# A change to a kernel

A Trainium2 kernel in Tile. Each change is traced through the code before it is run; then its result is given, and at the end why.

## The inputs

From the reference program:

~~~python
D_MODEL = 2048
BATCH = 1
SEQ = 256
DEPTH = 2
CHUNK = 64
EPS = 1e-6
D_POOL = D_MODEL // 2
POOL_WINDOWS = (2, 4, 8, 16)
N_POOL_GROUPS = len(POOL_WINDOWS)
POOL_GROUP = D_POOL // N_POOL_GROUPS
D_CONV = D_MODEL // 2
CONV_K = 31
D_AB_IN = D_POOL + 2 * D_CONV
D_SHORT = D_MODEL
SHORT_K = 3
D_FF = 4 * D_MODEL
N_EVEN = (DEPTH + 1) // 2
N_ODD = DEPTH // 2
DEPTH_2 = 1
N_ATT_HEADS = 8
HEAD_DIM = 128
ATT_WIDTH = N_ATT_HEADS * HEAD_DIM
MOBA_BLOCK = 256
MOBA_TOPK = 3
Q_CHUNK = 128
N_SGU_GROUPS = 8
SGU_GROUP_DIM = 128
SGU_WIDTH = N_SGU_GROUPS * SGU_GROUP_DIM
SGU_CHUNK = 128
IN_SPLITS = (ATT_WIDTH, ATT_WIDTH, ATT_WIDTH, ATT_WIDTH,
             SGU_WIDTH, SGU_WIDTH, SGU_WIDTH,
             D_MODEL, D_MODEL)
IN_WIDTH = 4 * ATT_WIDTH + 3 * SGU_WIDTH + 2 * D_MODEL
NEG_INF = -1e30
_drawn_inputs = setup_inputs
def setup_inputs(seed=0):
    out = dict(first_inputs(seed))
    for name, value in second_inputs(seed + 1).items():
        if name != "x":
            out[name + "_2"] = value
    return out
def setup_inputs(seed=0):
    import zlib
    import numpy as np
    out = dict(_drawn_inputs(seed))
    spreads = {}
    factors = {'ffn_pre_g': 2.84,
     'ffn_post_g': 3.299,
     'conv_ln_g': 4.443,
     'conv_ln_b': 5.141,
     'norm_g_2': 8.0,
     'q_norm_g_2': 30.011,
     'k_norm_g_2': 30.722,
     'sgu_norm_g_2': 27.69,
     'b_spatial_2': 5.959}
    for name, (base, spread) in spreads.items():
        noise = np.random.default_rng([zlib.crc32(name.encode()), seed]).standard_normal(out[name].shape)
        drawn = base * np.exp(spread * noise) if base else spread * noise
        out[name] = __import__('jax').numpy.asarray(drawn.astype(out[name].dtype))
    for name, factor in factors.items():
        out[name] = (out[name] * factor).astype(out[name].dtype)
    return out
~~~

## The kernel

This version passes the check below. Parts that the changes do not touch are left out, as marked.

~~~python
from collections import deque
import numpy as np
import concourse.bacc as bacc
import concourse.bass as bass
import concourse.tile as tile
from concourse import mybir
from concourse.bass_utils import run_bass_kernel_spmd
F32 = mybir.dt.float32
F32R = mybir.dt.float32r
AF = mybir.ActivationFunctionType
ALU = mybir.AluOpType
AX = mybir.AxisListType
P = 128
S = 256
D = 2048
KT = D // P
HALF = 1024
EPS = 1e-6
TAPS = 31
NB = 6
NRAW = 4
VG_FIRST = 12
VG_RAW = 3
NTMP = 10
WINDOWS = (2, 4, 8, 16)
NEG = -1e30
def stream():
    out = []
    def fm(arr, units, grouped=False):
        if grouped:
            out.extend(("g4", arr, tuple(units[:4]), i) for i in range(8))
            units = units[4:]
        for u in units:
            out.extend(("fm", arr, u, h) for h in range(2))
    def ffn(l):
        def f1(c):
            fm(f"w1_{l}", [c * 8 + i for i in range(8)], grouped=(c == 0))
        def f2(c):
            out.extend(("w2", f"w2_{l}", c, d) for d in range(16))
        f1(0)
        for c in range(1, 8):
            f1(c)
            f2(c - 1)
        f2(7)
    vg = [8 + b * 8 + j for j in range(8) for b in range(2)]
    fm("ab_in", vg[:VG_FIRST], grouped=True)
    out.extend(("raw", "ab_u", blk, i) for blk in range(2) for i in range(8))
    fm("ab_in", vg[VG_FIRST:16 - VG_RAW])
    out.extend(("raw", "ab_in", u, h) for u in vg[16 - VG_RAW:] for h in range(2))
    out.extend(("pool", "pool", 0, h) for h in range(2))
    for h in range(2):
        out.extend(("fm", "ab_out", d, h) for d in range(16))
    ffn(0)
    fm("sc_in", [b * 16 + j for j in range(16) for b in (1, 2, 0)], grouped=True)
    fm("sc_out", list(range(16)), grouped=True)
    ffn(1)
    for blk in (0, 2, 1, 3, 4, 5, 10, 11):
        out.extend(("as", "in2", blk, i) for i in range(8))
    fm("in2", [32 + j for j in range(8)])
    fm("in2", [24 + j for j in range(8)])
    fm("in2", [48 + j for j in range(8)])
    for d in range(16):
        fm("in2", [56 + d, 72 + d])
        out.extend([("fm1", "pa", d, 0), ("fm1", "pb", d, 0)])
    fm("out2", list(range(16)), grouped=True)
    return out
VEC = {}
def _vec(name, n):
    VEC[name] = (sum(v[1] for v in VEC.values()), n)
# ... lines 70 to 73 left out
NV = sum(v[1] for v in VEC.values())
class Body:
    def __init__(self, tc, aps):
        self.tc, self.nc, self.a = tc, tc.nc, aps
        self.seq = stream()
        self.n = len(self.seq)
        self.cur = self.prepped = self.loaded = 0
        self.raws, self.halves = {}, {}
        self.pending, self.late, self.waiting = [], [], []
        self.hooks, self.bg = deque(), deque()
        self.hold = False
        self.rate = 1
    def dma(self, upto):
        live = [j for j in self.halves if j >= self.cur and self.seq[j][0] == "raw"]
        while self.loaded < min(upto, self.n, min(live + [self.n]) + NRAW):
            t = self.rawp.tile([P, HALF], F32, name="raw", tag="raw")
            for o in range(0, HALF, HALF if self.loaded else HALF // 2):
                sl = slice(o, o + (HALF if self.loaded else HALF // 2))
                self.nc.sync.dma_start(t[:, sl], self.a["w"][self.loaded][:, sl])
            self.raws[self.loaded] = t
            self.loaded += 1
    def prep(self, upto):
        while self.prepped < min(upto, self.n):
            j = self.prepped
            self.dma(j + 1)
            if j not in self.raws:
                break
            raw = self.raws.pop(j)
            self.prepped += 1
            if self.seq[j][0] == "raw":
# ... lines 104 to 106 left out
            h = self.hp.tile([P, HALF], F32R, name="wh", tag="wh")
            l = self.hp.tile([P, HALF], F32R, name="wl", tag="wl")
# ... lines 109 to 113 left out
            if self.cur:
                self.dma(self.prepped + NRAW)
    def flush(self):
        todo, self.pending = self.pending, []
        for f in todo:
            rest = f()
            if callable(rest):
                self.waiting.append(rest)
        if not self.hold:
            todo, self.waiting = self.waiting, []
            for f in todo:
                f()
    def run_late(self):
        todo, self.late = self.late, []
        for f in todo:
            f()
    def take(self, key, n=1):
        for i in range(n):
            assert self.seq[self.cur + i][0] == key[0] and self.seq[self.cur + i][1] == key[1], (
                key, self.seq[self.cur + i])
        if self.hooks:
            self.hooks.popleft()()
        self.flush()
        self.prep(self.cur + NB)
        self.run_late()
        budget = n * self.rate
        while self.bg and budget > 0:
            budget -= self.bg.popleft()() or 0
        got = [self.halves.pop(self.cur + i) for i in range(n)]
        self.cur += n
        return got
    def mm(self, ps, wt, i, xs, k, first, last, wide=True):
        h, l = wt[0][:, i * P:(i + 1) * P], wt[1][:, i * P:(i + 1) * P]
        te = self.nc.tensor
        if wide:
            te.matmul(ps[:, 0:512], h, xs[:, k, 0:512], start=first, stop=False)
            te.matmul(ps[:, 256:512], l, xs[:, k, 0:256], start=False, stop=last)
        else:
            te.matmul(ps[:, 0:256], h, xs[:, k, 0:256], start=first, stop=False)
            te.matmul(ps[:, 0:256], h, xs[:, k, 256:512], start=False, stop=False)
            te.matmul(ps[:, 0:256], l, xs[:, k, 0:256], start=False, stop=last)
    def bank(self, name="ps"):
        return self.psp.tile([P, 512], F32, name=name, tag="ps")
    def unit(self, key, xs, evac, wide=True, nh=2, k0=0):
        got = self.take(key, nh)
        ps = self.bank()
        n = nh * 8
        for k in range(n):
            if key[0] == "raw":
                self.nc.tensor.matmul(ps[:, 0:256], got[k // 8][:, k % 8 * P:(k % 8 + 1) * P], xs[:, k0 + k],
                                      start=k == 0, stop=k == n - 1)
            else:
                self.mm(ps, got[k // 8], k % 8, xs, k0 + k, k == 0, k == n - 1, wide)
        self.pending.append(lambda: evac(ps))
    def group(self, key, fill, evacs, wide=True, first=None):
        xs = self.xs
        if first:
            for k in range(0, KT, 2):
                self.nc.sync.dma_start(self.x[:, k:k + 2], self.a["x"][:, k:k + 2])
                fill(k)
                fill(k + 1)
                if k < 2 * NB:
                    self.prep(k // 2 + 1)
                if k == 6:
                    self.load_consts()
                for e in range(2 if k else 0):
                    first(k - 2 + e)
        ps = [self.bank() for _ in range(4)]
        for i in range(8):
            h, l = self.take(("g4", key[1]))[0]
            for e in range(2):
                k = 2 * i + e
                if not first:
                    fill(k)
                for u in range(4):
                    o = (e * 4 + u) * P
                    self.mm(ps[u], (h[:, o:o + P], l[:, o:o + P]), 0, xs, k, k == 0, k == KT - 1, wide)
            if first and i == 5:
                first(KT)
        for u in range(4):
            self.pending.append(lambda u=u: evacs[u](ps[u]))
    def as_group(self, key, evac, fill=None):
        xs = self.xs
        ps = [self.bank() for _ in range(2)]
        te = self.nc.tensor
        for i in range(8):
            h, l = self.take(key)[0]
            for e in range(2):
                k = 2 * i + e
                if fill:
                    fill(k)
                wh, wl = h[:, e * 512:(e + 1) * 512], l[:, e * 512:(e + 1) * 512]
                for b in range(2):
                    xh = xs[:, k, b * P:(b + 1) * P]
                    xl = xs[:, k, 256 + b * P:256 + (b + 1) * P]
                    te.matmul(ps[b], xh, wh, start=k == 0, stop=False)
                    te.matmul(ps[b], xh, wl, start=False, stop=False)
                    te.matmul(ps[b], xl, wh, start=False, stop=k == KT - 1)
        self.pending.append(lambda: evac(ps))
    def raw_group(self, key, xf, evac):
        ps = [self.bank() for _ in range(2)]
        for i in range(8):
            w = self.take(key)[0]
            for e in range(2):
                k = 2 * i + e
                for b in range(2):
                    self.nc.tensor.matmul(ps[b], xf[:, k, b * P:(b + 1) * P], w[:, e * 512:(e + 1) * 512],
                                          start=k == 0, stop=k == KT - 1)
        self.pending.append(lambda: evac(ps))
    def tmp(self, name="tmp", w=S):
        return self.tp.tile([P, w], F32, name=name, tag="tmp")
    def small(self, n, name="sm"):
        return self.sp.tile([P, n], F32, name=name, tag=f"sm{n}", bufs={1: 2, 2: 14, 8: 16, 16: 6}[n])
    def v(self, name, i, n=1):
        o = VEC[name][0]
        return self.vec[:, o + i:o + i + n]
    def add_halves(self, out, ps):
        t = self.tmp("half")
        self.nc.scalar.activation(t, ps[:, 0:256], AF.Copy)
        self.nc.vector.tensor_tensor(out, ps[:, 256:512], t, ALU.add)
    def split(self, hi, lo, src):
        self.nc.scalar.activation(hi, src, AF.Copy)
        self.late.append(lambda: self.nc.vector.tensor_tensor(lo, src, hi.bitcast(F32), ALU.subtract))
    def stat(self, acc, src, k):
        if k == 0:
            self.nc.scalar.activation(acc, src, AF.Square)
        else:
            q = self.tmp("sq")
            self.nc.scalar.activation(q, src, AF.Square)
            self.nc.vector.tensor_tensor(acc, acc, q, ALU.add)
    def token_sums(self, tiles):
        ps = self.bank("ssq")
        n = len(tiles)
        for i, t in enumerate(tiles):
            for b in range(2):
                self.nc.tensor.matmul(ps[:, b:b + 1], t[:, b * P:(b + 1) * P], self.cst["ones"][:, 0:1],
                                      start=i == 0 and b == 0, stop=i == n - 1 and b == 1)
        return ps[:, 0:2]
    def rsqrt0(self, ssq, n, w):
        ve = self.nc.vector
        a, t, y = self.small(w), self.small(w), self.small(w)
        ve.tensor_scalar(a, ssq, 1.0 / n, EPS, ALU.mult, ALU.add)
        self.nc.scalar.activation(t, a, AF.Sqrt)
        ve.tensor_scalar(a, a, -0.5, None, ALU.mult)
        ve.reciprocal(y, t)
        return y, a
    def newton(self, y, a, out, w):
        ve = self.nc.vector
        u = self.small(w)
        if w == 2:
            for b in range(2):
                ve.tensor_scalar(u[:, b:b + 1], a[:, b:b + 1], y[:, b:b + 1], y[:, b:b + 1], ALU.mult, ALU.mult)
        else:
            ve.tensor_tensor(u, y, y, ALU.mult)
            ve.tensor_tensor(u, u, a, ALU.mult)
        ve.scalar_tensor_tensor(out, u, 1.5, y, ALU.add, ALU.mult)
        return out
    def rsqrt(self, ssq, n, w, out=None):
        y, a = self.rsqrt0(ssq, n, w)
        return self.newton(y, a, self.small(w) if out is None else out, w)
    def rsqrt_bcast(self, ssq, n, fold=None):
        nc, ve = self.nc, self.nc.vector
        if fold is not None:
            f2, s2 = self.small(2), self.small(2)
            ve.tensor_tensor(f2, fold, fold, ALU.mult)
            ve.tensor_tensor(s2, ssq, f2, ALU.mult)
            ssq = s2
        y, a = self.rsqrt0(ssq, n, 2)
        y0 = y
        if fold is not None:
            y0 = self.small(2)
            ve.tensor_tensor(y0, y, fold, ALU.mult)
        dg = self.dgp.tile([P, 512], F32R, name="dg", tag="dg")
        ps = self.bank("bc")
        for b in range(2):
            nc.scalar.activation(dg[:, b * P:(b + 1) * P], self.cst["ident"], AF.Copy, scale=y0[:, b:b + 1])
        nc.tensor.matmul(ps[:, 0:256], self.ones_r, dg[:, 0:256], start=True, stop=False)
        out = self.newton(y, a, self.small(2), 2)
        if fold is not None:
            y1 = self.small(2)
            ve.tensor_tensor(y1, out, fold, ALU.mult)
            out = y1
        for b in range(2):
            ve.scalar_tensor_tensor(dg[:, 256 + b * P:384 + b * P], self.cst["ident"], out[:, b:b + 1],
                                    dg[:, b * P:(b + 1) * P].bitcast(F32), ALU.mult, ALU.subtract)
        nc.tensor.matmul(ps[:, 0:256], self.ones_r, dg[:, 256:512], start=False, stop=True)
        return ps[:, 0:256]
    def bcast(self, col):
        dg = self.tmp("diag")
        for b in range(2):
            self.nc.vector.tensor_scalar(dg[:, b * P:(b + 1) * P], self.cst["ident"], col[:, b:b + 1], None, ALU.mult)
        ps = self.bank("bc")
        self.nc.tensor.matmul(ps[:, 0:256], self.cst["ones"], dg, start=True, stop=True)
        return ps[:, 0:256]
    def warm(self, func):
        d = self.small(1, "warm")
        self.nc.scalar.activation(d, self.one, func)
    def fill_plain(self, g):
        def fill(k):
            hi, lo = self.xs[:, k, 0:256], self.xs[:, k, 256:512]
            self.nc.scalar.activation(hi, self.x[:, k], AF.Copy, scale=g[:, k:k + 1])
            self.nc.vector.scalar_tensor_tensor(lo, self.x[:, k], g[:, k:k + 1], hi.bitcast(F32),
                                                ALU.mult, ALU.subtract)
        return fill
    def fill_post(self, rps, g):
        m, plain = self.m, self.fill_plain(g)
        def fill(k):
            t = self.tmp("upd")
            self.nc.vector.tensor_tensor(t, m[:, k], rps, ALU.mult)
            self.nc.vector.tensor_tensor(self.x[:, k], self.x[:, k], t, ALU.add)
            plain(k)
        return fill
    def prenorm_hooks(self, gap=1):
        acc = self.accp.tile([P, S], F32, name="acc", tag="acc")
        self.hold = True
        def h0():
            for k in range(KT):
                self.stat(acc, self.x[:, k], k)
        def h1():
            ssq = self.token_sums([acc])
            self.rsqrt(ssq, D, 2, out=self.rcol)
        def h2():
            ps = self.bcast(self.rcol)
            self.nc.scalar.activation(self.rbc, ps, AF.Copy)
            self.hold = False
        nop = [lambda: None] * gap
        self.hooks.extend([h0] + nop + [h1] + nop + [h2])
    def m_stat(self, d, g):
        m, gain = self.m, lambda: self.nc.scalar.activation(m[:, d], m[:, d], AF.Copy, scale=g[:, d:d + 1])
        if d == 0:
            self.acc = self.accp.tile([P, S], F32, name="acc", tag="acc")
            self.nc.scalar.activation(self.acc, m[:, d], AF.Square)
            gain()
            return
        q = self.tmp("sq")
        self.nc.scalar.activation(q, m[:, d], AF.Square)
        gain()
        if d == KT - 1:
            self.sq_last = q
            return
        self.late.append(lambda: self.nc.vector.tensor_tensor(self.acc, self.acc, q, ALU.add))
        if d == KT - 3:
            self.warm(AF.Sqrt)
    def end_phase(self, fold=None):
        self.flush()
        self.run_late()
        return self.rsqrt_bcast(self.token_sums([self.acc, self.sq_last]), D, fold)
    def mixer0(self):
        nc, tc, xs, m = self.nc, self.tc, self.xs, self.m
        ve, sc, te = nc.vector, nc.scalar, nc.tensor
        with tc.tile_pool(name="l0", bufs=1) as p, tc.tile_pool(name="l0r", bufs=3) as pr:
            ut = p.tile([P, 2, 1024], F32, name="ut")
            win = p.tile([P, 4, 384], F32, name="win")
            cv = p.tile([P, 8, S], F32, name="cv")
            xp = p.tile([P, 8, 512], F32R, name="xp")
            st = {}
            def ev_u(c):
                def f(ps):
                    for b in range(2):
                        sc.activation(ut[:, b, c * 512:(c + 1) * 512], ps[b], AF.Copy, scale=self.rcol[:, b:b + 1])
                return f
            def pool(j):
                ps = self.bank("pool")
                g = j // 2
                te.matmul(ps[:, 0:256], ut[:, 0, j * P:(j + 1) * P], win[:, g, 0:256], start=True, stop=False)
                te.matmul(ps[:, 128:256], ut[:, 1, j * P:(j + 1) * P], win[:, g, 256:384], start=False, stop=True)
                sc.activation(xp[:, j, 0:256], ps[:, 0:256], AF.Copy)
                ve.tensor_tensor(xp[:, j, 256:512], ps[:, 0:256], xp[:, j, 0:256].bitcast(F32), ALU.subtract)
            def ev_v(j):
                def f(ps):
                    t = pr.tile([P, TAPS - 1 + S], F32, name="vt", tag="vt", bufs=8)
                    st["v", j] = t
                    ve.memset(t[:, 0:TAPS - 1], 0.0)
                    ve.tensor_tensor(t[:, TAPS - 1:], ps[:, 0:256], self.rbc, ALU.mult)
                return f
            def ev_g(j):
                def f(ps):
                    t = st["v", j]
                    s, sg = self.tmp("gs"), self.tmp("sig")
                    ve.tensor_tensor(s, ps[:, 0:256], self.rbc, ALU.mult)
                    sc.activation(sg, s, AF.Sigmoid)
                    self.late.append(lambda: ve.tensor_tensor(t[:, TAPS - 1:], t[:, TAPS - 1:], sg, ALU.mult))
                    if j % 2 == 0:
                        return
                    pair = ((j - 1, st["v", j - 1]), (j, t))
                    self.bg.extend([lambda a=a: tap0(*a) for a in pair])
                    self.bg.extend([lambda k=k, a=a: tap(*a, k) for k in range(1, TAPS) for a in pair])
                    self.bg.extend([lambda a=a: total(a[0]) for a in pair])
                    if j == 7:
                        self.bg.extend(norm)
                return f
            def tap0(j, t):
                ve.tensor_scalar(cv[:, j], t[:, 0:S], self.v("conv_w", j * TAPS), self.v("conv_b", j),
                                 ALU.mult, ALU.add)
                return 1
            def tap(j, t, k):
                ve.scalar_tensor_tensor(cv[:, j], t[:, k:k + S], self.v("conv_w", j * TAPS + k), cv[:, j],
                                        ALU.mult, ALU.add)
                return 1
            def total(j):
                if j == 0:
                    st["ln"] = self.lnp.tile([P, 512], F32, name="ln")
                te.matmul(st["ln"][:, 0:256], self.cst["ones"], cv[:, j], start=j == 0, stop=j == 7)
            def mean():
                st["mean"] = self.accp.tile([P, S], F32, name="mean", tag="lnr")
                sc.activation(st["mean"], st["ln"][:, 0:256], AF.Copy, scale=1.0 / 1024)
                self.warm(AF.Sqrt)
                return 1
            def center(j):
                ve.tensor_tensor(cv[:, j], cv[:, j], st["mean"], ALU.subtract)
                q = st["q", j] = self.tmp("sq")
                sc.activation(q, cv[:, j], AF.Square)
                return 1
            def var(j):
                te.matmul(st["ln"][:, 256:512], self.cst["ones"], st["q", j], start=j == 0, stop=j == 7)
            def ln_rs():
                row = self.sp.tile([1, S], F32, name="row", tag="row", bufs=1)
                sc.activation(row, st["ln"][0:1, 256:512], AF.Copy)
                ps = self.bank("lnv")
                for b in range(2):
                    te.matmul(ps[:, b:b + 1], row[:, b * P:(b + 1) * P], self.cst["ones"][0:1, 0:1],
                              start=b == 0, stop=b == 1)
                st["rb"] = self.accp.tile([P, S], F32, name="lnr", tag="lnr")
                sc.activation(st["rb"], self.rsqrt_bcast(ps[:, 0:2], 1024), AF.Copy)
                self.warm(AF.Silu)
                return 6
            def act(j):
                t, y = self.tmp("ln"), self.tmp("ys")
                ve.tensor_tensor(t, cv[:, j], st["rb"], ALU.mult)
                sc.activation(y, t, AF.Silu, bias=self.v("ln_b", j), scale=self.v("ln_g", j))
                self.split(xs[:, 8 + j, 0:256], xs[:, 8 + j, 256:512], y)
                return 2
            norm = [mean, lambda: center(0)]
            for i in range(1, 8):
                norm += [lambda i=i: center(i), lambda i=i: var(i - 1)]
            norm += [lambda: var(7), ln_rs] + [lambda j=j: act(j) for j in range(8)]
            g = self.v("mix_pre", 0, 16)
            acc = self.accp.tile([P, S], F32, name="acc", tag="acc")
            plain = self.fill_plain(g)
            def stats(k):
                if k == 0:
                    self.warm(AF.Sqrt)
                if k < KT:
                    self.stat(acc, self.x[:, k], k)
                    return
                for k in (KT - 2, KT - 1):
                    self.stat(acc, self.x[:, k], k)
                sc.activation(self.ones_r, self.cst["ones"], AF.Copy)
                self.rsqrt(self.token_sums([acc]), D, 2, out=self.rcol)
                sc.activation(self.rbc, self.bcast(self.rcol), AF.Copy)
                self.warm(AF.Sigmoid)
            key = ("fm", "ab_in")
            raw = ("raw", "ab_in")
            evs = [e(j) for j in range(8) for e in (ev_v, ev_g)]
            self.group(key, plain, evs[:4], wide=False, first=stats)
            self.rate = 3
            for e in evs[4:VG_FIRST]:
                self.unit(key, xs, e, wide=False)
            for k in range(KT):
                sc.activation(m[:, k], self.x[:, k], AF.Copy, scale=g[:, k:k + 1])
            nc.sync.dma_start(win, self.a["win"])
            self.rate = 10
            for c in range(2):
                self.raw_group(("raw", "ab_u"), m, ev_u(c))
            for i, e in enumerate(evs[VG_FIRST:]):
                is_raw = VG_FIRST + i >= 16 - VG_RAW
                self.rate = 8 if is_raw else 3
                self.unit(raw if is_raw else key, m if is_raw else xs, e, wide=False)
            for j in range(8):
                pool(j)
            got = self.take(("pool", "pool"), 2)
            def ev_pool(i, ps):
                t = self.tmp("mix")
                ve.tensor_scalar(t, ps[:, 0:256], self.v("pool_scale", i), None, ALU.mult)
                self.split(xs[:, i, 0:256], xs[:, i, 256:512], t)
            for g in range(4):
                for e in range(2):
                    ps = self.bank()
                    for k in range(2):
                        i = g * 4 + e * 2 + k
                        self.mm(ps, got[i // 8], i % 8, xp, 2 * g + k, k == 0, k == 1, wide=False)
                    self.pending.append(lambda i=2 * g + e, ps=ps: ev_pool(i, ps))
                self.flush()
            self.run_late()
            def ev_a(d):
                return lambda ps: sc.activation(m[:, d], ps[:, 0:256], AF.Copy)
            def ev_b(d):
                def f(ps):
                    ve.tensor_tensor(m[:, d], m[:, d], ps[:, 0:256], ALU.add)
                    self.m_stat(d, self.v("mix_post", 0, 16))
                return f
            self.rate = 4
            for d in range(16):
                self.unit(("fm", "ab_out"), xs, ev_a(d), wide=False, nh=1)
            while self.bg:
                self.bg.popleft()()
                if len(self.late) > 1:
                    self.run_late()
            self.run_late()
            self.rate = 1
            for d in range(16):
                self.unit(("fm", "ab_out"), xs, ev_b(d), wide=False, nh=1, k0=8)
            return self.end_phase()
    def ffn(self, l, rps):
        nc, m = self.nc, self.m
        ve, sc = nc.vector, nc.scalar
        with self.tc.tile_pool(name=f"ffn{l}", bufs=2) as p:
            hid = {}
            def ev1(c, i):
                def f(ps):
                    if i == 0:
                        hid[c] = p.tile([P, 8, 512], F32R, name="hid", tag="hid")
                    s = p.tile([P, S], F32, name="s", tag="s", bufs=10)
                    self.add_halves(s, ps)
                    def rest():
                        a, q = self.tmp("relu"), self.tmp("a2")
                        ve.scalar_tensor_tensor(a, s, 0.0, self.rbc, ALU.max, ALU.mult)
                        sc.activation(q, a, AF.Square)
                        self.split(hid[c][:, i, 0:256], hid[c][:, i, 256:512], q)
                    return rest
                return f
            def f1(c, first=0):
                for i in range(first, 8):
                    self.unit(("fm", f"w1_{l}"), self.xs, ev1(c, i))
            def ev2(c, d):
                def f(ps):
                    if c == 7 and d == 15:
                        ve.tensor_tensor(m[:, d], m[:, d], ps[:, 0:256], ALU.add)
                        return self.m_stat(d, self.v("ffn_post", 16 * l, 16))
                    if c == 0:
                        sc.activation(m[:, d], ps[:, 0:256], AF.Copy)
                    else:
                        ve.tensor_tensor(m[:, d], m[:, d], ps[:, 0:256], ALU.add)
                    ve.tensor_tensor(m[:, d], m[:, d], ps[:, 256:512], ALU.add)
                    if c == 7:
                        self.m_stat(d, self.v("ffn_post", 16 * l, 16))
                return f
            def f2(c):
                for d in range(16):
                    self.unit(("w2", f"w2_{l}"), hid[c], ev2(c, d), nh=1, wide=(c, d) != (7, 15))
            fill = self.fill_post(rps, self.v("ffn_pre", 16 * l, 16))
            self.group(("fm", f"w1_{l}"), fill, [ev1(0, i) for i in range(4)])
            self.prenorm_hooks()
            f1(0, 4)
            for c in range(1, 8):
                f1(c)
                f2(c - 1)
            f2(7)
            return self.end_phase()
    def mixer1(self, rps):
        nc, m, xs = self.nc, self.m, self.xs
        ve, sc = nc.vector, nc.scalar
        with self.tc.tile_pool(name="sc", bufs=4) as p:
            st = {}
            r2 = p.tile([P, S], F32, name="r2", bufs=1)
            def ev_c(j):
                def f(ps):
                    st["c", j] = p.tile([P, S], F32, name="c", tag="c")
                    self.add_halves(st["c", j], ps)
                return f
            def ev_u(j):
                def f(ps):
                    s = p.tile([P, S], F32, name="u", tag="u")
                    self.add_halves(s, ps)
                    ve.tensor_tensor(s, s, st["c", j], ALU.mult)
                    def rest():
                        if j == 0:
                            ve.tensor_tensor(r2, self.rbc, self.rbc, ALU.mult)
                        t = p.tile([P, 2 + S], F32, name="cu", tag="cu")
                        ve.memset(t[:, 0:2], 0.0)
                        ve.tensor_tensor(t[:, 2:], s, r2, ALU.mult)
                        o = st["o", j] = p.tile([P, S], F32, name="co", tag="co")
                        ve.tensor_scalar(o, t[:, 0:S], self.v("sc_w", 3 * j), None, ALU.mult)
                        for k in (1, 2):
                            ve.scalar_tensor_tensor(o, t[:, k:k + S], self.v("sc_w", 3 * j + k), o,
                                                    ALU.mult, ALU.add)
                    return rest
                return f
            def ev_b(j):
                def f(ps):
                    s = p.tile([P, S], F32, name="b", tag="b")
                    self.add_halves(s, ps)
                    return lambda: ve.tensor_tensor(m[:, j], s, st["o", j], ALU.mult)
                return f
# ... lines 598 to 604 left out
            def ev_o(d):
                def f(ps):
                    if d == 15:
                        sc.activation(m[:, d], ps[:, 0:256], AF.Copy)
                    else:
                        self.add_halves(m[:, d], ps)
                    self.m_stat(d, self.v("mix_post", 16, 16))
                return f
# ... lines 613 to 619 left out
    def hybrid(self, rps):
        nc, tc, m, xs, cst = self.nc, self.tc, self.m, self.xs, self.cst
        ve, sc, te = nc.vector, nc.scalar, nc.tensor
        att, su = m[:, 0:8], m[:, 8:16]
        ss8 = lambda: self.small(8)
        scale = 128.0 ** -0.5
        st = {}
        pb = tc.tile_pool(name="b2", bufs=1)
        p0 = pb.__enter__()
        vb = p0.tile([P, 2, 1024], F32, name="vb")
        for i, w in enumerate("qks"):
            nc.sync.dma_start(cst["g" + w], self.a["rows"][i].partition_broadcast(P))
        with tc.tile_pool(name="att", bufs=2) as p:
            qk = {w: p.tile([P, 8, S], F32, name=w, bufs=1) for w in "qk"}
            v = p.tile([P, 2, 1024], F32, name="v", bufs=1)
            def ev_qk(w, c):
                def f(ps):
                    t = [p.tile([P, 512], F32, name="tok", tag="tok", bufs=4) for _ in range(2)]
# ... lines 638 to 640 left out
                    for b in range(2):
                        q = p.tile([P, 512], F32, name="tsq", tag="tsq", bufs=1)
                        sc.activation(q, t[b], AF.Square)
                        ve.tensor_reduce(ss[:, 4 * b:4 * b + 4], q.rearrange("p (h d) -> p h d", h=4),
                                         AX.X, ALU.add)
                    def norm():
                        r8 = self.rcol[:, :, None].to_broadcast([P, 2, 4])
                        halves = lambda a: a.rearrange("p (b h) -> p b h", b=2)
# ... lines 649 to 658 left out
                    def turn(b):
                        pt = self.bank("tr")
                        for h in range(4):
                            te.transpose(pt[:, h * P:(h + 1) * P], t[b][:, h * P:(h + 1) * P], cst["ident"])
                        sc.activation(qk[w][:, 4 * c:4 * c + 4, b * P:(b + 1) * P],
                                      pt.rearrange("p (h t) -> p h t", h=4), AF.Copy)
                        return 1
                    return lambda: self.bg.extend([norm, lambda: 1, lambda: 1, lambda: turn(0), lambda: turn(1)])
                return f
            def ev_tok(dst, c):
                def f(ps):
                    for b in range(2):
                        sc.activation(dst[:, b, c * 512:(c + 1) * 512], ps[b], AF.Copy,
                                      scale=self.rcol[:, b:b + 1])
                return f
            def scores(h):
# ... lines 675 to 677 left out
                t = p.tile([P, 384], F32, name="lg", tag="lg")
# ... lines 679 to 692 left out
            def turn_p(h):
                ps = self.bank("pt")
                for i in range(3):
                    te.transpose(ps[:, i * P:(i + 1) * P], st["p", h][:, i * P:(i + 1) * P], cst["ident"])
                t = st["pt", h] = p.tile([P, 384], F32, name="pt", tag="pt")
                sc.activation(t, ps[:, 0:384], AF.Copy)
                return 1
            def heads_out(h):
                ps = self.bank("o")
                t = st["pt", h]
                te.matmul(ps[:, 0:256], v[:, 0, h * P:(h + 1) * P], t[:, 0:256], start=True, stop=False)
                te.matmul(ps[:, 128:256], v[:, 1, h * P:(h + 1) * P], t[:, 256:384], start=False, stop=True)
                sc.activation(att[:, h], ps[:, 0:256], AF.Copy)
                return 1
# ... lines 707 to 727 left out
        pxa = tc.tile_pool(name="xab", bufs=1)
        px = pxa.__enter__()
        xa = px.tile([P, 8, 512], F32R, name="xa")
        xb = px.tile([P, 8, 512], F32R, name="xb")
        with tc.tile_pool(name="sgu", bufs=1) as p:
            wt = p.tile([P, 8, P], F32, name="wt")
            bs = p.tile([P, 8, P], F32, name="bs")
# ... lines 735 to 738 left out
            ss = p.tile([P, 16], F32, name="ss")
            def gelu_v(b):
                sc.activation(vb[:, b], vb[:, b], AF.Gelu_apprx_tanh)
                return 1
            def ssq_v(b, c):
                q = p.tile([P, 512], F32, name="q", tag="q")
                sc.activation(q, vb[:, b, c * 512:(c + 1) * 512], AF.Square)
                o = 8 * b + 4 * c
                ve.tensor_reduce(ss[:, o:o + 4], q.rearrange("p (h d) -> p h d", h=4), AX.X, ALU.add)
                return 2
            def rs_v():
                st["rs"] = self.rsqrt(ss, 128, 16)
                return 4
            def norm_v(b, g):
                sl = vb[:, b, g * P:(g + 1) * P]
                ve.scalar_tensor_tensor(sl, sl, st["rs"][:, 8 * b + g:8 * b + g + 1], cst["gs"], ALU.mult, ALU.mult)
                return 1
            def spatial(g):
                ps = self.bank("sp")
                for n in range(2):
                    te.matmul(ps[:, n * P:(n + 1) * P], vb[:, n, g * P:(g + 1) * P], wt[:, g],
                              start=n == 0, stop=n == 1)
                t = self.tmp("sp")
                ve.tensor_tensor(t.rearrange("p (n t) -> p n t", n=2),
                                 ps[:, 0:256].rearrange("p (n t) -> p n t", n=2),
                                 bs[:, g, None, :].to_broadcast([P, 2, P]), ALU.add)
                ve.tensor_tensor(su[:, g], su[:, g], t, ALU.mult)
                return 2
# ... lines 767 to 770 left out
            def ev_ub(j):
                def f(ps):
                    s = self.tmp("ub")
                    self.add_halves(s, ps)
                    ve.tensor_tensor(s, s, self.rbc, ALU.mult)
                    sc.activation(su[:, j], s, AF.Gelu_apprx_tanh)
                return f
            def ev_z(src, dst, j):
                def f(ps):
                    s, z = self.tmp("z"), self.tmp("sz")
                    self.add_halves(s, ps)
                    ve.tensor_tensor(s, s, self.rbc, ALU.mult)
                    sc.activation(z, s, AF.Silu)
                    def g():
                        ve.tensor_tensor(z, z, src[:, j], ALU.mult)
                        sc.activation(dst[:, j, 0:256], z, AF.Copy)
                        ve.tensor_tensor(dst[:, j, 256:512], z, dst[:, j, 0:256].bitcast(F32), ALU.subtract)
                    self.late.append(g)
                return f
# ... lines 790 to 802 left out
        with tc.tile_pool(name="gate", bufs=2) as p:
            def ev_gate(w):
                def f(ps):
                    s = self.tmp("g")
                    self.add_halves(s, ps)
                    ve.tensor_tensor(s, s, self.rbc, ALU.mult)
                    z = st["gate", w] = p.tile([P, S], F32, name="gate" + w, tag="gate" + w)
                    sc.activation(z, s, AF.Sigmoid)
                return f
            def ev_proj(w, d):
                def f(ps):
                    s = self.tmp("y")
                    self.add_halves(s, ps)
                    if w == "a":
                        ve.tensor_tensor(m[:, d], s, st["gate", w], ALU.mult)
                    else:
                        ve.tensor_tensor(s, s, st["gate", w], ALU.mult)
                        ve.tensor_tensor(m[:, d], m[:, d], s, ALU.add)
                return f
            for d in range(16):
                self.unit(key, xs, ev_gate("a"))
                self.unit(key, xs, ev_gate("b"))
                self.unit(("fm1", "pa"), xa, ev_proj("a", d), nh=1)
                self.unit(("fm1", "pb"), xb, ev_proj("b", d), nh=1)
            def ev_out(d):
                def f(ps):
                    t = p.tile([P, S], F32, name="res", tag="res", bufs=4)
                    ve.tensor_tensor(t, self.x[:, d], ps[:, 0:256], ALU.add)
                    ve.tensor_tensor(t, t, ps[:, 256:512], ALU.add)
                    nc.sync.dma_start(self.a["out"][:, d], t)
                return f
            self.flush()
            self.run_late()
            key = ("fm", "out2")
            self.group(key, self.fill_split(m), [ev_out(d) for d in range(4)])
            for d in range(4, 16):
                self.unit(key, xs, ev_out(d))
            self.flush()
        pxa.__exit__(None, None, None)
        pb.__exit__(None, None, None)
    def drain(self):
        while self.bg:
            self.bg.popleft()()
        self.run_late()
    def fill_split(self, src):
        def fill(k):
            hi, lo = self.xs[:, k, 0:256], self.xs[:, k, 256:512]
            self.nc.scalar.activation(hi, src[:, k], AF.Copy)
            self.nc.vector.tensor_tensor(lo, src[:, k], hi.bitcast(F32), ALU.subtract)
        return fill
    def load_consts(self):
        nc, a = self.nc, self.a
        nc.sync.dma_start(self.cst_all[:, 0:NSHAPE], a["cst"])
        nc.sync.dma_start(self.vec[:, 32:], a["vec"][:, 32:])
    def build(self):
        nc, tc, a = self.nc, self.tc, self.a
        with tc.tile_pool(name="base", bufs=1) as base, \
                tc.tile_pool(name="raw", bufs=NRAW) as self.rawp, \
                tc.tile_pool(name="wts", bufs=NB) as self.hp, \
                tc.tile_pool(name="tmp", bufs=NTMP) as self.tp, \
                tc.tile_pool(name="small", bufs=4) as self.sp, \
                tc.tile_pool(name="acc", bufs=2) as self.accp, \
                tc.tile_pool(name="dg", bufs=1) as self.dgp, \
                tc.tile_pool(name="ps", bufs=7, space=bass.MemoryType.PSUM) as self.psp, \
                tc.tile_pool(name="ln", bufs=1, space=bass.MemoryType.PSUM) as self.lnp:
            self.x = base.tile([P, KT, S], F32, name="x")
            self.m = base.tile([P, KT, S], F32, name="m")
            self.xs = base.tile([P, KT, 512], F32R, name="xs")
            self.vec = base.tile([P, NV], F32, name="vec")
            self.rbc = base.tile([P, S], F32, name="rbc")
            self.rcol = base.tile([P, 2], F32, name="rcol")
            self.cst_all = cst = base.tile([P, NC], F32, name="cst")
            self.cst = {}
            self.one = base.tile([P, 1], F32, name="one")
            nc.vector.memset(self.one, 1.0)
            self.ones_r = base.tile([P, P], F32R, name="ones_r")
            o = 0
            for name, w in CST:
                self.cst[name] = cst[:, o:o + w]
                o += w
            nc.scalar.dma_start(self.vec[:, 0:32], a["vec"][:, 0:32])
            rps = self.mixer0()
            rps = self.ffn(0, rps)
            rps = self.mixer1(rps)
            rps = self.ffn(1, rps)
            self.hybrid(rps)
CST = (("ident", P), ("ones", P), ("mask", 2 * P), ("gq", P), ("gk", P), ("gs", P))
NC = sum(w for _, w in CST)
NSHAPE = NC - 3 * P
def shape_constants():
    t = np.arange(P)
    mask = np.zeros((P, 2 * P), np.float32)
    mask[:, P:] = np.where(t[None, :] <= t[:, None], 0.0, NEG)
    return np.concatenate([np.eye(P, dtype=np.float32), np.ones((P, P), np.float32), mask], axis=1)
def window_means():
    s, t = np.arange(S)[:, None], np.arange(S)[None, :]
    out = np.empty((P, len(WINDOWS), 384), np.float32)
    for g, w in enumerate(WINDOWS):
        a = np.where((s <= t) & (t - s < w), 1.0 / np.minimum(t + 1, w), 0.0) - (s == t)
        out[:, g, 0:256] = a[0:P]
        out[:, g, 256:384] = a[P:, P:]
    return out
def columns(a):
    return np.asarray(a).reshape(-1, P).T
def weight_stream(i):
    def fm(w):
        kt, n = w.shape[0] // P, w.shape[1] // P
        return w.reshape(kt // 8, 8, P, n, P).transpose(3, 0, 2, 1, 4)
    in2 = i["w_in_2"][0]
    pw = i["pool_w"][0].reshape(2, 2, 2, P, 2, P)
    src = {"ab_in": fm(i["ab_w_in"][0]), "ab_out": fm(i["ab_w_out"][0]),
           "pool": pw.transpose(0, 3, 1, 4, 2, 5)[None],
           "sc_in": fm(i["sc_w_in"][0]), "sc_out": fm(i["sc_w_out"][0]),
           "in2": fm(in2), "pa": fm(i["w_proj_a_2"][0]), "pb": fm(i["w_proj_b_2"][0]),
           "out2": fm(i["w_out_2"][0])}
    by_row = {n: w.reshape(8, 2, P, -1, 512).transpose(3, 0, 2, 1, 4)
              for n, w in (("in2", in2), ("ab_u", i["ab_w_in"][0]))}
    for l in range(2):
        src[f"w1_{l}"] = fm(i["ffn_w1"][l])
        src[f"w2_{l}"] = i["ffn_w2"][l].reshape(8, 8, P, 16, P).transpose(0, 3, 2, 1, 4)
    seq = stream()
    out = np.empty((len(seq), P, HALF), np.float32)
    for j, (kind, name, a, b) in enumerate(seq):
        if kind == "g4":
            for q, u in enumerate(a):
                out[j].reshape(P, 2, 4, P)[:, :, q] = src[name][u, b // 4, :, 2 * (b % 4):2 * (b % 4) + 2]
            continue
# ... lines 930 to 934 left out
    cols = {"mix_pre": columns(i["mix_pre_g"]), "mix_post": columns(i["mix_post_g"]),
            "ffn_pre": columns(i["ffn_pre_g"]), "ffn_post": columns(i["ffn_post_g"]),
            "pool_scale": columns(i["pool_scale"]),
            "conv_w": i["conv_w"][0].reshape(TAPS, 8, P).transpose(2, 1, 0).reshape(P, -1),
            "conv_b": columns(i["conv_b"]), "ln_g": columns(i["conv_ln_g"]), "ln_b": columns(i["conv_ln_b"]),
            "sc_w": i["sc_conv_w"][0].reshape(3, KT, P).transpose(2, 1, 0).reshape(P, -1),
# ... lines 941 to 946 left out
def kernel(**inputs):
    ins = arrays({n: np.asarray(v) for n, v in inputs.items()})
    nc = bacc.Bacc("TRN2", target_bir_lowering=False, num_devices=1)
    aps = {n: nc.dram_tensor(f"{n}_dram", list(v.shape), mybir.dt.from_np(v.dtype), kind="ExternalInput").ap()
           for n, v in ins.items()}
    aps["out"] = nc.dram_tensor("out_dram", [P, KT, S], F32, kind="ExternalOutput").ap()
    with tile.TileContext(nc) as tc:
        Body(tc, aps).build()
    r = run_bass_kernel_spmd(nc, [{f"{n}_dram": v for n, v in ins.items()}], core_ids=[0])
    got = r.results[0]["out_dram"]
    return np.ascontiguousarray(got.transpose(2, 1, 0)).reshape(1, S, D)
~~~

## The check

Each version is built for the chip and then run in the instruction-level simulator with its race detector on. The run must end, and the outputs must be finite and agree with the reference within bounds. A version can fail by a data race, a semaphore race, a deadlock, NaN or inf, wrong values, a read of memory that it has not written, or a refusal by the build. The simulator fills memory that was never written with NaN and refuses most reads of bytes that still belong to an earlier tile. Tile gives a tile its slot at its first write; tiles of one tag take their slots in the order in which the code first writes them, while other ready work may be reordered; a deadlock over slots is found when the kernel is built. The race detector takes semaphore waits and drains, with what follows from them, as order. Queue order serves between TensorE's matmuls and transposes, except in the row-tile case below; on another engine it does not order a compute instruction's write after an earlier compute instruction's read, whatever the distance. It also counts as data races, when nothing orders them, two engines on one PSUM bank and 32-partition quadrant, reads included; two matmuls from different row tiles of one tiling mode into one bank and quadrant; and two Pool instructions in which different Q7 cores both read or both write the same 16 partitions, the cores being counted from each operand's start partition. A wait on an engine's compute instruction covers its earlier compute instructions. Most reads of SBUF or PSUM bytes last written under another tensor's name are refused, padding included.

## Change 1, to the kernel above

~~~diff
--- before.py
+++ after.py
@@ -19,8 +19,14 @@
 TAPS = 31
 NB = 6
 NRAW = 4
-VG_FIRST = 12
-VG_RAW = 3
+VG_FIRST = 14
+VG_RAW = 0
+AO_0 = 0
+AO_RAW = 6
+RATE_U = 6
+RATE_V = 3
+RATE_O = 4
+U_RAW = 1
 NTMP = 10
 WINDOWS = (2, 4, 8, 16)
 NEG = -1e30
@@ -44,12 +50,12 @@
         f2(7)
     vg = [8 + b * 8 + j for j in range(8) for b in range(2)]
     fm("ab_in", vg[:VG_FIRST], grouped=True)
-    out.extend(("raw", "ab_u", blk, i) for blk in range(2) for i in range(8))
+    out.extend(("raw" if blk < U_RAW else "as", "ab_u", blk, i) for blk in range(2) for i in range(8))
     fm("ab_in", vg[VG_FIRST:16 - VG_RAW])
     out.extend(("raw", "ab_in", u, h) for u in vg[16 - VG_RAW:] for h in range(2))
     out.extend(("pool", "pool", 0, h) for h in range(2))
     for h in range(2):
-        out.extend(("fm", "ab_out", d, h) for d in range(16))
+        out.extend(("raw" if h == 0 and AO_0 <= d < AO_0 + AO_RAW else "fm", "ab_out", d, h) for d in range(16))
     ffn(0)
     fm("sc_in", [b * 16 + j for j in range(16) for b in (1, 2, 0)], grouped=True)
     fm("sc_out", list(range(16)), grouped=True)
@@ -185,9 +191,17 @@
                 k = 2 * i + e
                 if not first:
                     fill(k)
-                for u in range(4):
-                    o = (e * 4 + u) * P
-                    self.mm(ps[u], (h[:, o:o + P], l[:, o:o + P]), 0, xs, k, k == 0, k == KT - 1, wide)
+                cols = [slice((e * 4 + u) * P, (e * 4 + u + 1) * P) for u in range(4)]
+                if k == 0 and wide:
+                    te = self.nc.tensor
+                    for u, c in enumerate(cols):
+                        te.matmul(ps[u][:, 0:256], h[:, c], xs[:, 0, 0:256], start=True, stop=False)
+                        te.matmul(ps[u][:, 256:512], l[:, c], xs[:, 0, 0:256], start=False, stop=False)
+                    for u, c in enumerate(cols):
+                        te.matmul(ps[u][:, 256:512], h[:, c], xs[:, 0, 256:512], start=False, stop=False)
+                    continue
+                for u, c in enumerate(cols):
+                    self.mm(ps[u], (h[:, c], l[:, c]), 0, xs, k, k == 0, k == KT - 1, wide)
             if first and i == 5:
                 first(KT)
         for u in range(4):
@@ -305,9 +319,9 @@
         ps = self.bank("bc")
         self.nc.tensor.matmul(ps[:, 0:256], self.cst["ones"], dg, start=True, stop=True)
         return ps[:, 0:256]
-    def warm(self, func):
+    def warm(self, func, after):
         d = self.small(1, "warm")
-        self.nc.scalar.activation(d, self.one, func)
+        self.nc.scalar.activation(d, after[:, 0:1], func, scale=0.0)
     def fill_plain(self, g):
         def fill(k):
             hi, lo = self.xs[:, k, 0:256], self.xs[:, k, 256:512]
@@ -346,14 +360,16 @@
             gain()
             return
         q = self.tmp("sq")
+        if d == KT - 1:
+            self.nc.vector.tensor_tensor(q, m[:, d], m[:, d], ALU.mult)
+            gain()
+            self.sq_last = q
+            return
         self.nc.scalar.activation(q, m[:, d], AF.Square)
         gain()
-        if d == KT - 1:
-            self.sq_last = q
-            return
         self.late.append(lambda: self.nc.vector.tensor_tensor(self.acc, self.acc, q, ALU.add))
         if d == KT - 3:
-            self.warm(AF.Sqrt)
+            self.warm(AF.Sqrt, q)
     def end_phase(self, fold=None):
         self.flush()
         self.run_late()
@@ -417,25 +433,24 @@
             def mean():
                 st["mean"] = self.accp.tile([P, S], F32, name="mean", tag="lnr")
                 sc.activation(st["mean"], st["ln"][:, 0:256], AF.Copy, scale=1.0 / 1024)
-                self.warm(AF.Sqrt)
+                self.warm(AF.Sqrt, st["mean"])
                 return 1
             def center(j):
                 ve.tensor_tensor(cv[:, j], cv[:, j], st["mean"], ALU.subtract)
+                if j == 0:
+                    st["var"] = self.accp.tile([P, S], F32, name="var", tag="acc")
+                    sc.activation(st["var"], cv[:, 0], AF.Square)
+                    return 1
                 q = st["q", j] = self.tmp("sq")
                 sc.activation(q, cv[:, j], AF.Square)
                 return 1
             def var(j):
-                te.matmul(st["ln"][:, 256:512], self.cst["ones"], st["q", j], start=j == 0, stop=j == 7)
+                ve.tensor_tensor(st["var"], st["var"], st["q", j], ALU.add)
+                return 1
             def ln_rs():
-                row = self.sp.tile([1, S], F32, name="row", tag="row", bufs=1)
-                sc.activation(row, st["ln"][0:1, 256:512], AF.Copy)
-                ps = self.bank("lnv")
-                for b in range(2):
-                    te.matmul(ps[:, b:b + 1], row[:, b * P:(b + 1) * P], self.cst["ones"][0:1, 0:1],
-                              start=b == 0, stop=b == 1)
                 st["rb"] = self.accp.tile([P, S], F32, name="lnr", tag="lnr")
-                sc.activation(st["rb"], self.rsqrt_bcast(ps[:, 0:2], 1024), AF.Copy)
-                self.warm(AF.Silu)
+                sc.activation(st["rb"], self.rsqrt_bcast(self.token_sums([st["var"]]), 1024), AF.Copy)
+                self.warm(AF.Silu, st["rb"])
                 return 6
             def act(j):
                 t, y = self.tmp("ln"), self.tmp("ys")
@@ -443,47 +458,51 @@
                 sc.activation(y, t, AF.Silu, bias=self.v("ln_b", j), scale=self.v("ln_g", j))
                 self.split(xs[:, 8 + j, 0:256], xs[:, 8 + j, 256:512], y)
                 return 2
-            norm = [mean, lambda: center(0)]
-            for i in range(1, 8):
+            norm = [mean, lambda: center(0), lambda: center(1)]
+            for i in range(2, 8):
                 norm += [lambda i=i: center(i), lambda i=i: var(i - 1)]
             norm += [lambda: var(7), ln_rs] + [lambda j=j: act(j) for j in range(8)]
             g = self.v("mix_pre", 0, 16)
             acc = self.accp.tile([P, S], F32, name="acc", tag="acc")
             plain = self.fill_plain(g)
             def stats(k):
-                if k == 0:
-                    self.warm(AF.Sqrt)
                 if k < KT:
                     self.stat(acc, self.x[:, k], k)
                     return
                 for k in (KT - 2, KT - 1):
                     self.stat(acc, self.x[:, k], k)
                 sc.activation(self.ones_r, self.cst["ones"], AF.Copy)
+                self.warm(AF.Sqrt, acc)
                 self.rsqrt(self.token_sums([acc]), D, 2, out=self.rcol)
                 sc.activation(self.rbc, self.bcast(self.rcol), AF.Copy)
-                self.warm(AF.Sigmoid)
+                self.warm(AF.Sigmoid, self.rbc)
             key = ("fm", "ab_in")
             raw = ("raw", "ab_in")
             evs = [e(j) for j in range(8) for e in (ev_v, ev_g)]
             self.group(key, plain, evs[:4], wide=False, first=stats)
-            self.rate = 3
+            self.rate = RATE_V
             for e in evs[4:VG_FIRST]:
                 self.unit(key, xs, e, wide=False)
             for k in range(KT):
                 sc.activation(m[:, k], self.x[:, k], AF.Copy, scale=g[:, k:k + 1])
             nc.sync.dma_start(win, self.a["win"])
-            self.rate = 10
+            self.rate = RATE_U
             for c in range(2):
-                self.raw_group(("raw", "ab_u"), m, ev_u(c))
+                if c < U_RAW:
+                    self.raw_group(("raw", "ab_u"), m, ev_u(c))
+                else:
+                    self.as_group(("as", "ab_u"), ev_u(c))
             for i, e in enumerate(evs[VG_FIRST:]):
                 is_raw = VG_FIRST + i >= 16 - VG_RAW
-                self.rate = 8 if is_raw else 3
+                self.rate = RATE_U if is_raw else RATE_V
                 self.unit(raw if is_raw else key, m if is_raw else xs, e, wide=False)
+            self.flush()
             for j in range(8):
                 pool(j)
             got = self.take(("pool", "pool"), 2)
+            yf = ut.rearrange("p b (i t) -> p (b i) t", t=S)
             def ev_pool(i, ps):
-                t = self.tmp("mix")
+                t = yf[:, i]
                 ve.tensor_scalar(t, ps[:, 0:256], self.v("pool_scale", i), None, ALU.mult)
                 self.split(xs[:, i, 0:256], xs[:, i, 256:512], t)
             for g in range(4):
@@ -504,7 +523,12 @@
                 return f
             self.rate = 4
             for d in range(16):
-                self.unit(("fm", "ab_out"), xs, ev_a(d), wide=False, nh=1)
+                if AO_0 <= d < AO_0 + AO_RAW:
+                    self.rate = RATE_U
+                    self.unit(("raw", "ab_out"), yf, ev_a(d), nh=1)
+                else:
+                    self.rate = RATE_O
+                    self.unit(("fm", "ab_out"), xs, ev_a(d), wide=False, nh=1)
             while self.bg:
                 self.bg.popleft()()
                 if len(self.late) > 1:
@@ -873,8 +897,6 @@
             self.rcol = base.tile([P, 2], F32, name="rcol")
             self.cst_all = cst = base.tile([P, NC], F32, name="cst")
             self.cst = {}
-            self.one = base.tile([P, 1], F32, name="one")
-            nc.vector.memset(self.one, 1.0)
             self.ones_r = base.tile([P, P], F32R, name="ones_r")
             o = 0
             for name, w in CST:
~~~

### Trace

1. Hunks in order.
 - Constants: VG_FIRST 14, VG_RAW 0, six `ab_out` entries to be raw, new rates.
 - `stream()`: block 1 of `ab_u` becomes kind "as"; `ab_out` h=0, d 0..5 becomes "raw".
 - `group`: k=0 wide is issued in another matmul order on four banks.
 - `warm`: input is `after[:, 0:1]` with scale 0; tag `sm1`.
 - `m_stat`: last square moves to Vector.
 - `mean`, `center`, `var`, `ln_rs`: variance sum moves from the `ln` bank to an SBUF tile `var`, tag `acc`; `row` goes.
 - `stats`: the warm call moves.
 - mixer0: `as_group` for block 1, an added `flush`, `yf` as a view of `ut`, raw units for `ab_out`.
 - `build`: `self.one` goes.

2. Stream against takes. `fm("ab_in", vg[:14], grouped=True)` gives 8 g4 entries and 10 units of two halves; the kernel runs `group` and then `evs[4:14]`, ten units. Next come 8 raw and 8 as entries, taken by `raw_group` (c=0) and `as_group` (c=1). Then `vg[14:16]` as fm, since `vg[16:]` is empty; `is_raw` asks 14+i >= 16, false for i=0,1. Pool takes 2. Then `ab_out` d 0..5 raw and 6..15 fm, with the same range test on both sides. Every assert in `take` matches. The packing in weight_stream and the raw branch in prep are partly left out; `by_row` does print both `in2` and `ab_u`, and `src` prints `ab_out`.

3. Can the raw slots (NRAW=4) deadlock? Let the first raw `ab_out` entry be A0, with pool at A0-2, A0-1. At the pool take, prep goes to A0+4. Loads obey `min(live + [n]) + NRAW`; once A0 is in `halves` the limit is A0+4, so A0..A3 fill four slots. Before that, `dma(prepped + NRAW)` with prepped = A0 also stops at A0+4. Take A0: prep reaches A4, which is not in `raws`, and breaks; A0 is present. Take A1: live minimum A1, load A4 takes A0's slot, whose matmuls the previous unit emitted. Take A5: loads through A5+3, so the following fm entries are ready when raw ends. The `ab_u` boundary behaves likewise: at the last raw entry, three as entries may be loaded. Split tiles number at most NB=6, because prep stops at cur+6. No cycle.

4. The group at k=0: does the second half get a clean start? The first matmul on columns 0:256 has `start=True`; by the PSUM page of the Trainium skill it clears written-bits over the whole bank and its quadrants. The `l` matmul on 256:512 with start=False then overwrites, and the later `h` matmul adds. The sum equals h·hi in the left half and l·hi + h·lo in the right. `continue` skips only k=0; stop falls at k=15 as earlier. The four accumulators are in four banks, so one start does not clear another. `fill(0)` precedes these reads. Sound.

5. `warm`: who writes `after` first? `q` by the Square above it, `st["mean"]`, `st["rb"]`, `self.rbc` and `acc` by the lines just before. Finite values times 0.0 give func(0): Sqrt 0, Sigmoid 0.5, Silu 0. Nothing reads the result. All five printed calls carry two arguments, and no printed line uses `self.one` any more. Left-out lines could call `warm`, but that is not shown.

6. `m_stat` at d=15: Vector reads `m[:, 15]` twice from SBUF into `q`, then `gain()` rewrites it on Scalar. Tile tracks the write after read. Both inputs start on partition 0. `q` goes to `token_sums([self.acc, self.sq_last])` in `end_phase`, after `flush` and `run_late`, so the tile is written and `acc` has received d 1..14. The square precedes the gain, as in the removed order.

7. Variance. Order: mean, c0, c1, c2, var1, c3, var2, ..., c7, var6, var7, ln_rs. c0 writes `var` whole; each var(j) for j=1..7 adds a `q` already written. All eight channels are counted once. `token_sums` contracts partitions against `ones[:, 0:1]`, giving 1024 channels' sum per token in a [P, 2] column, the layout that `rsqrt_bcast(..., 1024)` takes; the `row` detour existed only to make that column.
 Slots of tag `acc`, two: mixer0's `acc`, then `var`, then `self.acc` in `m_stat(0)`. The last takes the first slot, long free; `var`'s last read is in `ln_rs`, emitted by the drain loop at latest. Tag `lnr` still has mean and lnr in two slots.
 At most two or three `q` tiles are live out of NTMP=10. No deadlock.

8. Does the `ln` bank lose something needed? Only `ln[:, 0:256]` is now read, in `mean`, after total(7): the queue puts both totals of the last pair before `norm`. Columns 256:512 are neither written nor read.

9. `as_group` reads `self.xs`: is it still the scaled input? The first group filled all 16 k with `plain`; `m` is the same product `x*g`. The first overwriters are `ev_pool` (rows 0..7) and `act` (rows 8..15). `act` enters `bg` only when ev_g(7) runs, and that evacuation is pending until the new flush, after every `ab_in` matmul is emitted. Tile holds the write for those reads. `ev_u(1)` receives two banks, [P, 512] of token rows, the same form `raw_group` delivers. Both layouts use the same `e * 512` columns.

10. The new `flush` runs ev_v(7)/ev_g(7) remainders; it leaves the multiply by `sg` in `late`. Could a tap read `t` before it? `pool(j)` runs no background work, and `take` calls `run_late` before the `bg` loop. It does not.

11. `yf`: `ut` is [P, 2, 1024]; (b i) merges with step 256, so yf is [P, 8, 256] over the same bytes and name. All `pool(j)` reads of `ut` are emitted before `ev_pool` writes `yf[:, i]`, a tracked hazard. i runs 2g+e over 0..7, all written by the four flushes before the first raw unit. Splits still finish in `run_late`, from a source that now persists. Raw matmul: stationary [P, 128] F32, moving `yf[:, k]` F32, k 0..7 with nh=1, start at 0, stop at 7, no row tiles. `ev_a` reads columns 0:256, exactly those written.

12. Budget: the taps use up nearly all of what the takes allow, so the `act` calls run in the drain loop, where `run_late` fires once `late` holds more than one entry; at most two `ys` tiles wait, and with their `ln` tiles this stays under ten. Leftovers are drained before the k0=8 pass. SBUF shrinks by `row` and `one`.

13. Weighing: no fault closed against the version. The riskiest new access is the reuse of `ut` as `yf`; it closes on all pool matmuls being emitted before the first `ev_pool`, with the tile unchanged. Next is raw slot pressure, closed by `min(live + [self.n]) + NRAW`. The residue of doubt sits in the left-out lines of prep and weight_stream. The forecast is a pass.

Verdict before the run: it passes the check (chance of passing: 86 in 100).

### Result

The version passed the check.

## Why change 1 passed

A near version read memory that it had not written, or went out of bounds:

~~~text
RuntimeError: Attempt to read data for sbuf tensor ut_99 (id: 15) accessed memory that's uninitialized
~~~

From that version to this one (the hunks that bear on the fault; 11 others are left out):

~~~diff
--- before.py
+++ after.py
@@ -20,6 +20,11 @@
 NB = 6
 NRAW = 4
-VG_FIRST = 16
+VG_FIRST = 14
 VG_RAW = 0
+AO_0 = 0
+AO_RAW = 6
+RATE_U = 6
+RATE_V = 3
+RATE_O = 4
 U_RAW = 1
 NTMP = 10
@@ -482,11 +495,13 @@
             for i, e in enumerate(evs[VG_FIRST:]):
                 is_raw = VG_FIRST + i >= 16 - VG_RAW
-                self.rate = 8 if is_raw else 3
+                self.rate = RATE_U if is_raw else RATE_V
                 self.unit(raw if is_raw else key, m if is_raw else xs, e, wide=False)
+            self.flush()
             for j in range(8):
                 pool(j)
             got = self.take(("pool", "pool"), 2)
+            yf = ut.rearrange("p b (i t) -> p (b i) t", t=S)
             def ev_pool(i, ps):
-                t = self.tmp("mix")
+                t = yf[:, i]
                 ve.tensor_scalar(t, ps[:, 0:256], self.v("pool_scale", i), None, ALU.mult)
                 self.split(xs[:, i, 0:256], xs[:, i, 256:512], t)
~~~

The easiest place to break was the first write of `ut`. `ev_u(1)` fills columns 512 to 1023, but `as_group` only queues it: `self.pending.append(lambda: evac(ps))`. It must be emitted before `pool(4)`, the first pool call that reads those columns through `ut[:, 0, j * P:(j + 1) * P]`.

The near version had `VG_FIRST = 16`, so `evs[VG_FIRST:]` was empty and no `take` stood between `as_group` and the pool loop. It had no `self.flush()` there either. The next flush was inside the pool `take`, after all eight `pool(j)`. The message names `ut` as uninitialized; the access is likely that of `pool(4)`. Emission order in the code decides this: a reader emitted before the writer has no dependency on that write, so Tile does not order it after the write.

Here `VG_FIRST = 14` leaves two units, and the first one's `take` calls `self.flush()`, which emits `ev_u(1)`. The added `self.flush()` would also do so without those units. Either alone should suffice (not run). In the earlier passing kernel, four later units gave the same protection.

Reusing `ut` as `yf` is safe because every `pool(j)` is emitted before the first `ev_pool`, and all eight rows are flushed before the first raw `ab_out` unit.

On a chip. No chip run of this version is shown, and a pass in the simulator leaves that open.

The trace in hindsight. Steps 3, 7 and 11 carry the pass: raw slots, the `var` order and the reuse of `ut`. The reasons are incomplete. Step 9 gives `ev_u(1)` its banks and step 11 checks the overwrites of `ut`, but no step asks whether `ev_u(1)` is emitted before `pool(4)`, which is where the near version broke.

Step 10 is false in "runs ev_v(7)/ev_g(7) remainders": the `take` of the `ev_g(7)` unit has already flushed `ev_v(7)`, so only `ev_g(7)` is pending.

The raw branch in `prep` and the packing in `weight_stream` rested on left-out lines; the result settles them for this version in the simulator.

To carry over. When a change removes or moves units between a deferred evacuation and its reader, find the `flush` that emits the evacuation before the reader, and check it also when a loop such as `evs[VG_FIRST:]` may be empty.
